# A change to a kernel

A Trainium2 kernel in Tile. Each change is traced through the code before it is run; then its result is given, and at the end why.

## The inputs

From the reference program:

~~~python
D_MODEL = 1024
BATCH = 1
SEQ = 512
DEPTH = 2
GRID_W = 64
CTX_LEN = 256
N_EVEN = (DEPTH + 1) // 2
N_ODD = DEPTH // 2
N_MOD = 6
NORM_EPS = 1e-6
W_A = D_MODEL // 2
HY_ORDER = 2
HY_SHORT = 3
HY_BANDS = 16
HY_EMB = 2 * HY_BANDS + 1
HY_FFN = 64
HY_TARGET = 1e-2
HY_FAST_PCT = 0.3
HY_SLOW_PCT = 1.5
W_B = D_MODEL // 2
SGU_GROUPS = 4
SGU_DH = W_B // SGU_GROUPS
CHUNK = 128
D_RNN = ((4 * D_MODEL // 3 + 127) // 128) * 128
RG_HEADS = 16
RG_DH = D_RNN // RG_HEADS
RG_CONV = 4
RG_C = 8.0
D_FF = ((8 * D_MODEL // 3 + 255) // 256) * 256
kernel_name = 'hybrid_hyena_sgu_rglru_dit_block'
~~~

The reference program's inputs, by name, type and shape:

~~~text
x: float32 [1, 512, 1024]
c: float32 [1, 1024]
ctx: float32 [1, 256, 1024]
c_ctx: float32 [1024]
w_ada: float32 [2, 1024, 6144]
b_ada: float32 [2, 6144]
norm_mix_g: float32 [2, 1024]
norm_ffn_g: float32 [2, 1024]
w_in_even: float32 [1, 1024, 2560]
w_out_even: float32 [1, 1024, 1024]
hy_conv_w: float32 [1, 3, 1536]
hy_conv_b: float32 [1, 1536]
hy_f1_w: float32 [1, 33, 64]
hy_f1_b: float32 [1, 64]
hy_f2_w: float32 [1, 64, 64]
hy_f2_b: float32 [1, 64]
hy_f3_w: float32 [1, 64, 2048]
hy_f3_b: float32 [1, 2048]
hy_sin_freq: float32 [1, 64]
hy_skip: float32 [1, 2, 512]
sgu_ln_g: float32 [1, 512]
sgu_w: float32 [1, 4, 128, 128]
sgu_b: float32 [1, 4, 128]
w_in_odd: float32 [1, 1024, 2816]
rg_conv_w: float32 [1, 4, 1408]
rg_conv_b: float32 [1, 1408]
rg_wa: float32 [1, 2, 16, 88, 88]
rg_ba: float32 [1, 2, 1408]
rg_wx: float32 [1, 2, 16, 88, 88]
rg_bx: float32 [1, 2, 1408]
rg_lam: float32 [1, 2, 1408]
w_out_odd: float32 [1, 1408, 1024]
w_ffn_in: float32 [2, 1024, 5632]
w_ffn_out: float32 [2, 2816, 1024]
final_norm_g: float32 [1024]
~~~

## The kernel

This version passes the check below. Parts that the changes do not touch are left out, as marked.

~~~python
import math
import numpy as np
import concourse.bass as bass
import concourse.tile as tile
from concourse import mybir
from concourse.masks import make_identity
F32 = mybir.dt.float32
F32R = mybir.dt.float32r
I32 = mybir.dt.int32
AF = mybir.ActivationFunctionType
ALU = mybir.AluOpType
PSUM = bass.MemoryType.PSUM
DRAM = bass.MemoryType.DRAM
P = 128
D = 1024
KD = D // P
LX = 512
LC = 256
T = LC + LX
DFF = 2816
NPAIR = DFF // P
DR = 1408
NR = DR // P
RDH = 88
NH = 16
EPS = 1e-6
MAGIC = 12582912.0
# ... lines 28 to 30 left out
def segs(t0, t1):
    return [(max(a, t0), min(b, t1), v) for a, b, v in ((0, LC, 1), (LC, T, 0)) if max(a, t0) < min(b, t1)]
def cols(x, a, b):
    if not isinstance(x, tuple):
        return x[:, a:b]
    return x[0][:, a:b] if b <= LC else x[1][:, a - LC:b - LC]
PCOLS = {}
# ... lines 38 to 43 left out
NPC = _n
def rg_pieces(j=None, h=None):
    r = []
    for a in range(NR) if j is None else [j]:
        for b in range(NH) if h is None else [h]:
            lo, hi = max(P * a, RDH * b), min(P * a + P, RDH * b + RDH)
            if lo < hi:
                r.append((a, b, lo - P * a, lo - RDH * b, hi - lo))
    return r
def linspace32(a, b, n):
    step = np.arange(n - 1, dtype=np.float32) / np.float32(n - 1)
    r = np.float32(a) * (np.float32(1) - step) + np.float32(b) * step
    return np.concatenate([r, np.array([b], np.float32)]).astype(np.float32)
def torder(L):
    return np.concatenate([np.arange(0, L, 2), np.arange(1, L, 2)])
def forder(L):
    return np.concatenate([np.arange(L // 2), np.arange(L - 1, L // 2 - 1, -1)])
def chunked(a):
    k = a.shape[0] // P
    return a.reshape(k, P, -1).transpose(1, 0, 2).reshape(P, -1)
def constants():
# ... lines 65 to 67 left out
    for L in (LX, LC):
# ... lines 69 to 73 left out
        o = torder(L)
        embs.append(emb[o])
        decs.append(dec[o])
    out["emb"] = np.ascontiguousarray(np.concatenate(embs, 0).T)
    out["dec"] = np.concatenate(decs, 0)
# ... lines 79 to 95 left out
def wtiles(w):
    k, m = w.shape[0] // P, w.shape[1] // P
    return np.ascontiguousarray(w.reshape(k, P, m, P).transpose(2, 1, 0, 3))
def layout(i):
# ... lines 100 to 135 left out
    a["mlp"] = mlp
    a.update(c)
    return a
def program(tc, A, out):
# ... lines 140 to 143 left out
    def op(name, side="left", **kw):
        cm = tc.tile_pool(name=name, bufs=1, side=side, **kw)
        opened.append(cm)
        return cm, cm.__enter__()
    def cl(cm):
        opened.remove(cm)
        cm.__exit__(None, None, None)
    _, cst = op("cst")
    _, wp = op("wp")
    W = {"pre": 0, "n": 0, "slots": [wp, wp, wp], "m": 0, "raw": [wp, wp, wp], "eng": (act, dve), "rg": False}
    _, ps = op("ps", space=PSUM)
    _, dr = op("dr", space=DRAM)
    cnt = [0]
    def nm(s):
        cnt[0] += 1
        return f"{s}_{cnt[0]}"
    def mmt():
        return ps.tile([P, 2, 512], F32, tag="mm", bufs=2, name=nm("mm"))
    def smt():
        return ps.tile([P, 512], F32, tag="sm", bufs=4, name=nm("sm"))
    prm = cst.tile([P, NPC], F32, name="prm")
    nc.sync.dma_start(prm, A["prm"])
    def pc(name):
        o, w = PCOLS[name]
        return prm[:, o:o + w]
    ident = cst.tile([P, P], F32, name="ident")
    make_identity(nc, ident)
    ones = cst.tile([P, 1], F32, name="ones")
    dve.memset(ones, 1.0)
    def load_w(src, n, rows=P):
        p_ = W["raw"][W["m"] % len(W["raw"])]
        W["m"] += 1
        raw = p_.tile([P, 1024], F32, tag="raw", bufs=W["raw"].count(p_), name=nm("raw"))
        if src is not None:
            nc.sync.dma_start(raw[:rows, :n], src)
        return raw
    def conv_w(raw, n, hi=None, lo=None, rows=P):
        if hi is None:
            p_ = W["slots"][W["n"] % len(W["slots"])]
            b_ = W["slots"].count(p_)
            W["n"] += 1
            hi = p_.tile([P, 1024], F32R, tag="whi", bufs=b_, name=nm("whi"))
            lo = p_.tile([P, 1024], F32R, tag="wlo", bufs=b_, name=nm("wlo"))
        h_, l_ = W["eng"]
        (h_.tensor_copy if h_ is not act else act.copy)(hi[:rows, :n], raw[:rows, :n])
        l_.tensor_sub(lo[:rows, :n], raw[:rows, :n], f(hi)[:rows, :n])
        return hi, lo
    def split_w(src, n, hi=None, lo=None, rows=P):
        with tc.high_priority(offset=W["pre"] if hi is None else 0):
            return conv_w(load_w(src, n, rows), n, hi, lo, rows)
    def split(hi, lo, src):
        act.copy(hi, src)
        dve.tensor_sub(lo, src, f(hi))
    def mm3(outs, terms):
        n = len(terms)
        for k, (wh, wl, xh, xl) in enumerate(terms):
            for pi, (w, x) in enumerate(((wh, xh), (wh, xl), (wl, xh))):
                for o, xx in zip(outs, x):
                    pe.matmul(o, w, xx, start=(k == 0 and pi == 0), stop=(k == n - 1 and pi == 2))
    def apply_w(w, ks, xhi, xlo, outs, cols):
        wh, wl = w
        mm3(outs, [(wh[:, k * P:(k + 1) * P], wl[:, k * P:(k + 1) * P],
                    [xhi[k][:, a:b] for a, b in cols], [xlo[k][:, a:b] for a, b in cols]) for k in ks])
    def linear(src, nk, xhi, xlo, outs, cols):
        apply_w(split_w(src, nk * P), range(nk), xhi, xlo, outs, cols)
    class Job:
        def __init__(self, src, nk, x, outs, w=None):
            self.w = w or split_w(src, nk * P)
            self.nk, self.x, self.outs, self.n = nk, x, outs, [0] * len(outs)
        def mm(self, b, k):
            wh, wl = self.w
            xh, xl = self.x(b, k)
            n = self.n[b]
            self.n[b] += 1
            for pi, (w, x) in enumerate(((wh, xh), (wh, xl), (wl, xh))):
                pe.matmul(self.outs[b], w[:, k * P:(k + 1) * P], x,
                          start=(n == 0 and pi == 0), stop=(n == self.nk - 1 and pi == 2))
    def blocks(hh, hl, cols):
        return lambda b, k: (hh[k][:, cols[b][0]:cols[b][1]], hl[k][:, cols[b][0]:cols[b][1]])
    def newton(pl, src, n, scale, eps, tag):
        v = pl.tile([P, n], F32, tag=tag + "v", name=nm("nv"))
        y = pl.tile([P, n], F32, tag=tag + "y", name=nm("ny"))
        t = pl.tile([P, n], F32, tag=tag + "t", name=nm("nt"))
# ... lines 227 to 231 left out
        for _ in range(3):
# ... lines 233 to 236 left out
    sct = cst.tile([P, KD, 32], F32, name="sct")
    dve.memset(sct, 0.0)
    mod = [[None] * 3, [None] * 3]
    ada = {"b": 3, "w": 1024}
    class Ada:
        def __init__(self, l, r):
            self.l, self.r, self.w = l, r, {}
        def load(self, k, slots=None):
            n = 512 if slots else ada["w"]
            for h in range(2048 // n):
                if slots:
                    w = hp.tile([P, n], F32, tag=slots[h], name=nm("ada"))
                else:
                    w = ada["p"].tile([P, n], F32, tag="ada", bufs=ada["b"], name=nm("ada"))
                c0 = 2048 * self.r + n * h
                nc.sync.dma_start(w, A["w_ada"][self.l, P * k:P * (k + 1), c0:c0 + n])
                for q in range(n // 512):
                    self.w[k, (n * h) // 512 + q] = w[:, 512 * q:512 * (q + 1)]
        def mm(self, k):
# ... lines 256 to 262 left out
            if k == KD - 1:
                sb = ada["p"].tile([P, 512], F32, tag="ada", bufs=ada["b"], name=nm("adas"))
# ... lines 265 to 268 left out
                m = cst.tile([P, 2, 16], F32, name=f"mod{l}{r}")
# ... lines 270 to 274 left out
        def steps(self):
            def step(k):
                def go():
                    self.load(k)
                    self.mm(k)
                return go
            return [step(k) for k in range(KD)]
    def ab(l, which):
        g = pc(f"mix_g{l}" if which == "mix" else f"ffn_g{l}")
        sc = mod[l][0][:, :, 8:16] if which == "mix" else mod[l][2][:, :, 0:8]
        sh = mod[l][0][:, :, 0:8] if which == "mix" else mod[l][1][:, :, 8:16]
        a = cst.tile([P, 2, 8], F32, name=f"A{l}{which}")
        for v in range(2):
            dve.scalar_tensor_tensor(a[:, v, :], sc[:, v, :], 1.0, g, op0=ALU.add, op1=ALU.mult)
        return a, sh
    class Norm:
        def __init__(self, pl, blks):
            self.pl, self.blks, self.s, self.b = pl, blks, {}, {}
        def sumsq(self, m, xm, b, late=True, alt=False):
            t0, t1 = self.blks[b]
            w = t1 - t0
            if m == 0:
                q = self.s[b] = self.pl.tile([P, 384 if b else 512], F32, tag=f"ssum{b}", name=nm("ssum"))[:, :w]
            else:
                q = self.pl.tile([P, 512], F32, tag=("sq", "ta")[m % 2 if alt else 0], bufs=2, name=nm("sq"))[:, :w]
            for s0, s1, _ in segs(t0, t1) if isinstance(xm, tuple) else [(t0, t1, 0)]:
                act.activation(q[:, s0 - t0:s1 - t0], cols(xm, s0, s1), AF.Square)
            if m:
                (dve if late else pool).tensor_add(self.s[b], self.s[b], q)
        def stats(self, b):
            t0, t1 = self.blks[b]
            n = (t1 - t0) // P
            pst = smt()
            for i in range(n):
                pe.matmul(pst[:, i:i + 1], self.s[b][:, P * i:P * (i + 1)], ones, start=True, stop=True)
            with tc.high_priority(offset=60):
                self.y = newton(self.pl, pst[:, 0:n], n, 1.0 / D, EPS, f"nr{b}")
        def bc(self, b):
            t0, t1 = self.blks[b]
            self.b[b] = smt()
            for i in range((t1 - t0) // P):
                pe.matmul(self.b[b][:, P * i:P * (i + 1)], self.y[:, i:i + 1].to_broadcast([P, P]), ident,
                          start=True, stop=True)
        def mods(self, l, which, xt, dst):
            self.a, self.sh = ab(l, which)
            self.x, self.dst = xt, dst
        def apply(self, b, k):
            t0, t1 = self.blks[b]
            self.ta = ta = self.pl.tile([P, 512], F32, tag="ta", bufs=2, name=nm("ta"))
# ... lines 324 to 348 left out
    def htiles(pl):
        hh = [pl.tile([P, T], F32R, tag=f"hh{k}", name=nm("hh")) for k in range(KD)]
        hl = [pl.tile([P, T], F32R, tag=f"hl{k}", name=nm("hl")) for k in range(KD)]
        return hh, hl
    def flat(m):
        return m.rearrange("p a b -> p (a b)")
    def outs0(m):
        m = flat(m)
        return [m[:, a:b] for a, b in BLK0]
    SEGC = [(0, LC), (LC, T)]
    HALF = [(0, 384), (384, 768)]
# ... lines 360 to 364 left out
    mlp = kf.tile([64, T + 131], F32, tag="K0", name="mlp")
# ... lines 366 to 368 left out
    ktc = kf.tile([P, 512], F32, name="ktc")
    x0 = [zb.tile([P, T], F32, tag=f"z{12 + k}", name=f"x0_{k}") for k in range(KD)]
    def sin_layer(dst, w, src, b):
        m = [smt()[0:64, 0:384] for _ in HALF]
        a = kf.tile([64, T], F32, tag="K1", name=nm("sa"))
        for i, (c0, c1) in enumerate(HALF):
            pe.matmul(m[i], w, src[:, c0:c1], start=True, stop=True)
        for i, (c0, c1) in enumerate(HALF):
            v = a[:, c0:c1]
            n = kf.tile([64, 384], F32, tag="pf", bufs=2, name=nm("sn"))
# ... lines 379 to 386 left out
    kth = [kf.tile([P, 1024], F32R, name=f"kth{i}") for i in range(2)]
    ktl = [kf.tile([P, 1024], F32R, name=f"ktl{i}") for i in range(2)]
    kdram = {}
    nfil = {}
    nfs = cst.tile([P, 16], F32, name="nfs")
    for s in "xc":
        for order in range(2):
            nfil[s, order] = 4 * len(nfil)
            for ft in range(4 if s == "x" else 2):
                kdram[s, order, ft] = dr.tile([P, 3, 512], F32, name=f"kd{s}{order}{ft}")
    EARLY = [True]
    late = []
    def store():
        while late:
            nc.sync.dma_start(*late.pop(0))
    class Spectrum:
        def __init__(self, L, order, half, slots=None):
            self.L, self.order, self.half, self.slots = L, order, half, slots
            self.s = "x" if L == LX else "c"
            self.c0 = 256 * half
            self.pm = []
        def tile(self, shape, tag, bufs, i, dt=F32):
            if self.slots:
                return hp.tile(shape, dt, tag=self.slots[i], name=nm(tag))
            return kf.tile(shape, dt, tag=tag, bufs=bufs, name=nm(tag))
        def load(self):
            self.load_f3w()
            self.load_dec()
        def load_f3w(self):
            self.f3w = self.tile([65, 2, 256], "f3w", 1, 0)
            nc.sync.dma_start(self.f3w, A["f3w"].rearrange("k (o d c) -> k o d c", o=2, d=2)[
                :, self.order, :, self.c0:self.c0 + 256])
        def load_dec(self):
            nt, base = self.L // P, 0 if self.L == LX else 4
            self.dec = []
            step = 2 if self.slots else nt
            for t in range(0, nt, step):
                d = self.tile([P, step, 256], "dec", 1, 1 + t // 2)
                nc.sync.dma_start(d, A["dec"].rearrange("(t p) c -> p t c", p=P)[
                    :, base + t:base + t + step, self.c0:self.c0 + 256])
                self.dec += [d[:, i:i + 1, :] for i in range(step)]
        fpm = None
        def prep(self):
            f3w = self.f3w
            self.fpm = self.tile([65, 2, 256], "fpm", 1, 3)
            eng = pool if EARLY[0] else dve
            eng.tensor_add(self.fpm[:, 0, :], f3w[:, 0, :], f3w[:, 1, :])
            eng.tensor_sub(self.fpm[:, 1, :], f3w[:, 0, :], f3w[:, 1, :])
        def taps(self, tts=None):
            L = self.L
# ... lines 437 to 439 left out
            if not self.pm:
                self.acc = kf.tile([P, 256], F32, tag="sqacc", bufs=2, name=nm("sqacc"))
            late = None
            for tt in tts or range(L // P):
                m = smt().rearrange("p (a b) -> p a b", a=2)
                pe.matmul(m, hd2[:, (base + tt) * P:(base + tt + 1) * P], self.fpm, start=True, stop=True)
                if L == LX:
                    pf = kf.tile([P, 2, 256], F32, tag="pf", bufs=2, name=nm("pf"))
                    lo = self.tile([P, 2, 256], "pl", 5, 4 + 2 * tt, F32R)
                    hi = self.tile([P, 2, 256], "ph", 5, 5 + 2 * tt, F32R)
                else:
                    pf = kf.tile([P, 2, 256], F32, tag="pl", bufs=5, name=nm("pf"))
# ... lines 452 to 457 left out
                if L == LX:
# ... lines 459 to 461 left out
                    late = lo, pf, f(hi)
                    self.pm.append([(hi[:, i, :], lo[:, i, :]) for i in range(2)])
                else:
                    self.pm.append([pf[:, i, :] for i in range(2)])
                q = kf.tile([P, 2, 256], F32, tag="q", bufs=1, name=nm("q"))
                act.activation(q, pf, AF.Square)
# ... lines 468 to 474 left out
        def ktile(self, i):
            if EARLY[0] and self.slots is None or self.pm and EARLY[0] and len(late) < 6:
                return wp.tile([P, 1024], F32, tag=("whi", "wlo")[i], bufs=3, name=nm("K"))[:, 0:768].rearrange(
                    "p (a b) -> p a b", a=3)
            return kf.tile([P, 3, 256], F32, tag=f"K{i}", bufs=1, name=nm("K"))
        def transform(self, fqs=None, norm=True):
            L, s, c0, pm = self.L, self.s, self.c0, self.pm
            nt, nf = L // P, L // 2 // P
            for fq in range(nf) if fqs is None else fqs:
# ... lines 484 to 507 left out
                for i in range(2):
                    act.mul(kt[i][:, 2, :], kt[i][:, 0, :], -1.0)
                    w = kdram[s, self.order, fq + i * nf][:, :, c0:c0 + 256], kt[i]
                    if EARLY[0]:
                        late.append(w)
                    else:
                        nc.gpsimd.dma_start(*w)
# ... lines 515 to 526 left out
    def load_x(k):
        nc.sync.dma_start(x0[k], A["xs"][k])
    def sums(k):
        for b in range(2):
            nrm.sumsq(k, x0[k], b, b == 1 or k > 5, True)
    hd2 = kf.tile([65, T], F32, tag="hd2", name="hd2")
# ... lines 533 to 594 left out
    nc.sync.dma_start(ktc, A["ktc"])
    wz = {16: conv_w(wzr[16], KD * P)}
    s10.taps([2, 3])
    ada0.mm(6)
    nrm.bc(0)
    wz[17] = conv_w(wzr[17], KD * P)
    ada0.mm(7)
    wz[18] = conv_w(wzr[18], KD * P)
    EARLY[0] = False
    hh, hl = htiles(hp)
# ... lines 605 to 610 left out
    def ztile(c):
        z[c] = (zb if c >= 12 else za).tile([P, T], F32, tag=f"z{c}", name=f"z{c}")
        return z[c]
    yh, yl = [None] * KD, [None] * KD
    def y_split(k, hi_slot, lo_slot, src):
        yh[k] = (zb if k >= 4 else za).tile([P, T], F32R, tag=hi_slot, name=f"yh{k}")
        yl[k] = (zb if k >= 4 else za).tile([P, T], F32R, tag=lo_slot, name=f"yl{k}")
        split(yh[k], yl[k], src)
    def gelu2(dst, segs_ps, pl):
        t = pl.tile([P, T], F32, tag="gl", bufs=1, name=nm("gl"))
        for pa, (c0, c1) in segs_ps:
            act.activation(t[:, c0:c1], pa, AF.Square)
        lo_, hi_ = segs_ps[0][1][0], segs_ps[-1][1][1]
        pool.tensor_scalar(t[:, lo_:hi_], t[:, lo_:hi_], 0.044715, 1.0, op0=ALU.mult, op1=ALU.add)
        for pa, (c0, c1) in segs_ps:
            dve.tensor_mul(t[:, c0:c1], t[:, c0:c1], pa)
        act.activation(t[:, lo_:hi_], t[:, lo_:hi_], AF.Tanh, scale=SQ2PI)
        for pa, (c0, c1) in segs_ps:
            dve.scalar_tensor_tensor(dst[:, c0:c1], t[:, c0:c1], 1.0, pa, op0=ALU.add, op1=ALU.mult)
    hcw, hcb = pc("hcw"), pc("hcb")
    def z_job(c):
        m = mmt()
        return Job(None, KD, blocks(hh, hl, BLK0), outs0(m), wz[c]), flat(m)
# ... lines 634 to 647 left out
    def z_chunk(c):
        m = mmt()
        apply_w(wz.pop(c, None) or split_w(A["wie"][c], KD * P), range(KD), hh, hl, outs0(m), BLK0)
        z_evac(c, flat(m))
    def sgu():
        vt = sg.tile([P, 6, 512], F32, name="vt")
        st = sg.tile([P, 6, 6], F32, name="bst")
        ag = sg.tile([P, 6, 2], F32, name="bag")
# ... lines 656 to 663 left out
        rh = sg.tile([P, 6], F32, name="rh")
# ... lines 665 to 668 left out
        for g in range(4):
            s = sg.tile([P, T], F32, tag="sgs", bufs=1, name=nm("sgs"))
# ... lines 671 to 688 left out
    for c, _, m in jobs:
        z_evac(c, m)
    wz[19] = conv_w(load_w(A["wie"][19], KD * P), KD * P,
                    *[ada["p"].tile([P, 1024], F32R, tag="ada", bufs=ada["b"], name=nm("w19")) for _ in range(2)])
# ... lines 693 to 708 left out
    sgw = sg.tile([P, 4, P], F32, name="sgw")
    sgb = sg.tile([P, 4, P], F32, name="sgb")
# ... lines 711 to 727 left out
    dtc = dtp.tile([P, 1024], F32, name="dtc")
    nc.sync.dma_start(dtc, A["dtc"])
    dth, dtl = [], []
    def load_dt(pl, i, raw=None):
        dth.append(pl.tile([P, 1024], F32R, name=f"dth{i}"))
        dtl.append(pl.tile([P, 1024], F32R, name=f"dtl{i}"))
        with tc.high_priority(offset=100):
            conv_w(raw or load_w(A["dt"][i], 1024), 1024, dth[i], dtl[i])
    skip = pc("skip")
    def fold_in(zt, s0, L):
        h = L // 2
        eo = (hc if L == LC else eop).tile([P, 2, h], F32, tag="eoc", bufs=2, name=nm("eoc"))
        a = zt[:, s0:s0 + h]
        b = zt[:, s0 + h:s0 + L][:, ::-1]
        pool.tensor_add(eo[:, 0, 0:h], a, b)
        pool.tensor_sub(eo[:, 1, 0:h], a, b)
        return eo
    def epilogue(order, c, pab, s0, L, s):
        h = L // 2
        pl = eop if L == LC else hy
        ev = pl.tile([P, 2, h], F32, tag="ev", bufs=1, name=nm("ev"))
        i = nfil[s, order] + c
        act.activation(ev, pab, AF.Copy, scale=nfy[:, i:i + 1])
        cv = pl.tile([P, L], F32, tag="cv", bufs=1, name=nm("cv"))
# ... lines 752 to 762 left out
    def prep_x(half):
        return [fold_in(z[2 * half + cc], LC, LX) for cc in range(2)]
    def fold_x(es, pl):
        eo = pl.tile([P, 2, 2, 512], F32R, tag="eo", bufs=1, name=nm("eo"))
        m = mmt()
        pt = [m[:, 0, :], m[:, 1, :]]
        for cc, e in enumerate(es):
            for tt in range(2):
                for q in range(2):
                    pe.transpose(pt[tt][:, q * 256 + cc * P:q * 256 + (cc + 1) * P], e[:, q, tt * P:(tt + 1) * P], ident)
        split(eo[:, 0], eo[:, 1], m)
        return eo
    def fwd_x(order, half, eo):
        ys = []
        for ft in range(4):
            k3 = hy.tile([P, 3, 256], F32, tag="kk", bufs=3, name=nm("kk"))
            nc.sync.dma_start(k3, kdram["x", order, ft][:, :, half * 256:(half + 1) * 256])
            pcs = smt().rearrange("p (a b) -> p a b", a=2)
            for q in range(2):
                sl = [slice(tt * 512 + ft * P, tt * 512 + (ft + 1) * P) for tt in range(2)]
                mm3([pcs[:, q, :]], [(dth[q][:, sl[tt]], dtl[q][:, sl[tt]],
                                      [eo[:, 0, tt, q * 256:(q + 1) * 256]],
                                      [eo[:, 1, tt, q * 256:(q + 1) * 256]]) for tt in range(2)])
            t1 = hy.tile([P, 2, 256], F32, tag="t1", bufs=2, name=nm("t1"))
            t2 = hy.tile([P, 2, 256], F32, tag="t2", bufs=2, name=nm("t2"))
            dve.tensor_mul(t1, k3[:, 0:2, :], pcs[:, 0:1, :].to_broadcast([P, 2, 256]))
            dve.tensor_mul(t2, k3[:, 1:3, :], pcs[:, 1:2, :].to_broadcast([P, 2, 256]))
            pool.tensor_add(t1, t1, t2)
            y = hy.tile([P, 2, 2, 256], F32R, tag="Y", bufs=4, name=nm("Y"))
            act.copy(y[:, 0], t1)
            (pool if ft % 2 else dve).tensor_sub(y[:, 1], t1, f(y[:, 0]))
            ys.append(y)
        return ys
    def inv_x(order, half, ys):
        for cc in range(2):
            pab = smt().rearrange("p (a b) -> p a b", a=2)
            cs = slice(cc * P, (cc + 1) * P)
            for q in range(2):
                mm3([pab[:, q, :]], [(ys[ft][:, 0, q, cs], ys[ft][:, 1, q, cs],
                                      [dth[2 + q][:, ft * 256:(ft + 1) * 256]],
                                      [dtl[2 + q][:, ft * 256:(ft + 1) * 256]]) for ft in range(4)])
            epilogue(order, 2 * half + cc, pab, LC, LX, "x")
    def fold_c():
        eo = hc.tile([P, 2, 512], F32, tag="eo", bufs=1, name=nm("eoC"))
        m = [smt(), smt()]
        for c in range(4):
            e = fold_in(z[c], 0, LC)
            for q in range(2):
                pe.transpose(m[q][:, c * P:(c + 1) * P], e[:, q, :], ident)
        for q in range(2):
            act.copy(eo[:, q], m[q])
        return eo
    def fwd_c(order, eo):
        ys = []
        for ft in range(2):
            y = hc.tile([P, 2, 512], F32, tag=f"YC{ft}", bufs=1, name=nm("YC"))
            m = [smt(), smt()]
            for q in range(2):
                pe.matmul(m[q], dtc[:, q * 256 + ft * P:q * 256 + (ft + 1) * P], eo[:, q, :], start=True, stop=True)
            for h in range(2):
                cs = slice(h * 256, h * 256 + 256)
                k3 = hc.tile([P, 3, 256], F32, tag="kk", bufs=1, name=nm("kkC"))
                nc.sync.dma_start(k3, kdram["c", order, ft][:, :, cs])
                t1 = hc.tile([P, 2, 256], F32, tag="t1", bufs=1, name=nm("t1"))
                t2 = hc.tile([P, 2, 256], F32, tag="t2", bufs=1, name=nm("t2"))
                for t, i in ((t1, 0), (t2, 1)):
                    dve.tensor_mul(t, k3[:, i:i + 2, :], m[i][:, cs].rearrange("p (a b) -> p a b", a=1).to_broadcast(
                        [P, 2, 256]))
                pool.tensor_add(y[:, :, cs], t1, t2)
            ys.append(y)
        return ys
    def inv_c(order, y, c):
        pab = smt()[:, 0:256].rearrange("p (a b) -> p a b", a=2)
        for q in range(2):
            for ft in range(2):
                pe.matmul(pab[:, q, :], y[ft][:, q, c * P:(c + 1) * P],
                          dtc[:, 512 + q * 256 + ft * P:512 + q * 256 + (ft + 1) * P],
                          start=(ft == 0), stop=(ft == 1))
        epilogue(order, c, pab, 0, LC, "c")
    z_chunk(4)
    yc = fwd_c(0, fold_c())
    z_chunk(5)
    z_chunk(6)
    z_chunk(7)
    for c in range(4):
        inv_c(0, yc, c)
    z_chunk(8)
    yc = fwd_c(1, fold_c())
    for i in range(2):
        load_dt(dtp, i)
    z_chunk(9)
    z_chunk(10)
    ex = fold_x(prep_x(0), eop)
    for c in range(3):
        inv_c(1, yc, c)
    dtr = [load_w(A["dt"][i], 1024) for i in range(2, 4)]
    z_chunk(11)
    inv_c(1, yc, 3)
    es = prep_x(1)
    cl(cm_hc)
    cl(cm_h)
    cm_hy, hy = op("hy")
    for i in range(2, 4):
        load_dt(hy, i, dtr[i - 2])
    y0 = fwd_x(0, 0, ex)
    ex = fold_x(es, hy)
    inv_x(0, 0, y0)
    es = prep_x(0)
    y1 = fwd_x(0, 1, ex)
    ex = fold_x(es, eop)
    inv_x(0, 1, y1)
    es = prep_x(1)
    y0 = fwd_x(1, 0, ex)
    ex = fold_x(es, hy)
    inv_x(1, 0, y0)
    y1 = fwd_x(1, 1, ex)
    inv_x(1, 1, y1)
    cl(cm_hy)
    cl(cm_eo)
    cl(cm_dt)
    _, wx = op("wx")
    W["slots"].append(wx)
    W["raw"].append(wx)
    W.update(n=0, m=0)
    s3 = wx.tile([P, 512], F32, name="s3")
    _, c2 = op("c2")
    _, xp = op("x")
    cm_xc, xc = op("xc")
    cm_ada, ada["p"] = op("adaB")
    ada["w"] = 512
    cm_nt, ntp = op("ntB")
    cm_g, gp = op("g0")
    xt = []
    for k in range(KD):
        t = xc.tile([P, LC], F32, name=f"xc_{k}"), xp.tile([P, LX], F32, name=f"x_{k}")
        nc.sync.dma_start(t[0], A["xs"][k, :, 0:LC])
        nc.sync.dma_start(t[1], A["xs"][k, :, LC:T])
        xt.append(t)
    def residual(m, mod_g, pa, blk):
        t0, t1 = blk
        for s0, s1, v in segs(t0, t1):
            x = cols(xt[m], s0, s1)
            dve.scalar_tensor_tensor(x, pa[:, s0 - t0:s1 - t0], mod_g[:, v, m:m + 1], x, op0=ALU.mult, op1=ALU.add)
    def out_proj(*a, **kw):
        for _ in out_units(*a, **kw):
            pass
    def out_units(src, ks, xhi, xlo, off, mod_g, blks, nr=None, early=0):
        n = len(ks)
        wide = 2 * n * P <= 1024
        held = {}
        def weights(m):
            if W["rg"]:
                W["eng"] = dve, pool
            if not wide:
                return split_w(src(m), n * P)
            if m % 2 == 0:
                with tc.high_priority(offset=W["pre"]):
                    raw = load_w(None, 0)
                    nc.sync.dma_start(raw[:, :2 * n * P].rearrange("p (m c) -> p m c", m=2),
                                      src(slice(m, m + 2)).rearrange("m p k c -> p m (k c)"))
                    held[m + 1] = conv_w(raw, 2 * n * P)
                return held[m + 1]
            return tuple(t[:, n * P:2 * n * P] for t in held[m])
        plan = [(m, b) for m in range(KD) for b in range(2)]
        h = 0 if wide else KD - 4
        if nr:
            plan = [(m, b) for m in range(h) for b in range(2)] + [(m, b) for b in range(2) for m in range(h, KD)]
        def unit(m, b, pa, part=slice(0, None)):
            t0, t1 = blks[b]
            wh, wl = held[m]
            for i, k in list(enumerate(ks))[part]:
                c = slice(k * P, (k + 1) * P)
                for pi, (w, x) in enumerate(((wh, xhi), (wh, xlo), (wl, xhi))):
                    pe.matmul(pa, w[:, c], x[k][:, t0 - off:t1 - off], start=(i == 0 and pi == 0),
                              stop=(i == n - 1 and pi == 2))
        begun = {}
        if early:
            for m, b in plan[:4]:
                if b == 0:
                    held[m] = weights(m)
                begun[m, b] = smt()[:, 0:blks[b][1] - blks[b][0]]
                unit(m, b, begun[m, b], slice(0, early))
        for m, b in plan:
            t0, t1 = blks[b]
            if (m, b) in begun:
                pa = begun[m, b]
                unit(m, b, pa, slice(early, None))
            else:
                if b == 0:
                    held[m] = weights(m)
                pa = smt()[:, 0:t1 - t0]
                unit(m, b, pa)
            residual(m, mod_g, pa, blks[b])
            if nr:
                nr.sumsq(m, xt[m], b, m > 4)
                if b == 1 and m == h:
                    nr.stats(0)
                if b == 1 and m == h + (4 if wide else 2):
                    nr.bc(0)
            yield
    FB0 = ((0, 384), (384, T))
    nrm = Norm(ntp, FB0)
    out_proj(lambda m: A["woe"][m], [4, 5, 6, 7, 0, 1, 2, 3], yh, yl, 0, mod[0][1][:, :, 0:8], FB0, nrm, 6)
    cl(cm_za)
    cl(cm_zb)
    def ffn(l, blks, nrm, ntp, gp, hf, slots, parts, fill, done, nblks):
        off, h = blks[0][0], blks[0][1] - blks[0][0]
        n = 2 * h
        KH = KD // 2
        n0, n1 = slice(0, h), slice(h, n)
        def gt(name, i, dt=F32R):
            return gp.tile([P, n], dt, tag=f"{name}{i}", name=nm(name))
        def two(pl, w, tag):
            return [pl.tile([P, w], F32R, tag=tag + x, name=nm(tag + x)) for x in "hl"]
        B1 = [two(hf, h, f"b{k}") for k in range(KD)]
        B22 = [two(hf, h, f"c{k}") for k in range(KH)]
        TT = [two(hf, 4 * h, f"t{k}") for k in range(KH)]
        tmp = [[gt(x, i) for x in ("gh", "gl")] for i in range(2)]
        def dst(b, k):
            if b == 0:
                return B1[k]
            if k >= KH:
                return B22[k - KH]
            return [t[:, (k % 2) * h:(k % 2 + 1) * h] for t in tmp[k // 2]]
        nrm.mods(l, "ffn", xt, dst)
        hv = {}
        def combine(k):
            r = k % KH
            if k < KH:
                hv[r] = gt("gh", 2 + r % 2, F32)
            v = hv[r]
            act.activation(v[:, n1] if k >= KH else v[:, n0], nrm.ta[:, n0], AF.Identity, bias=nrm.sh[:, 0, k:k + 1])
            if k < KH:
                return
            ta, tb = gt("gl", 2, F32), gt("gl", 3, F32)
            pool.tensor_sub(ta[:, n0], v[:, n0], f(B1[r][0]))
            dve.tensor_sub(tb[:, n0], v[:, n1], v[:, n0])
            pool.tensor_sub(ta[:, n0], ta[:, n0], f(B1[r][1]))
            pool.tensor_sub(ta[:, n1], v[:, n1], ta[:, n0])
            pool.tensor_sub(tb[:, n1], f(B1[k][0]), ta[:, n1])
            pool.tensor_add(tb[:, n1], tb[:, n1], f(B1[k][1]))
            th, tl = TT[r]
            split(th[:, 0:n], tl[:, 0:n], ta)
            split(th[:, n:2 * n], tl[:, n:2 * n], tb)
        def job(src, o):
            return Job(src, KD, dst, o)
        s = gp.tile([P, n], F32, name=nm("s"))
        def halves(m):
            return [m[:, 0, n0], m[:, 1, n0]]
        def post():
            if fill:
                fill.pop(0)()
        wi = A[f"wfi{l}"]
        mA, mB = mmt(), mmt()
        o1 = [smt()[:, n0] for _ in range(2)]
        order = [k for r in range(KH) for k in (r, r + KH)]
        nrm.start([job(wi[0], halves(mA)), job(wi[NPAIR], halves(mB)), job(wi[1], o1)], order, combine)
        def split_g(s, i):
            a, b = gt("gh", i), gt("gl", i)
            split(a, b, s)
            return a, b
        def plain(j, i):
            m = mB
            if j:
                m = mmt()
                jb = job(wi[NPAIR + 1], halves(m))
                for k in order:
                    for b in range(2):
                        jb.mm(b, k)
                for b in range(2):
                    act.activation(s[:, b * h:b * h + h], o1[b], AF.Silu)
            else:
                act.activation(s.rearrange("p (a b) -> p a b", a=2), mA[:, :, n0], AF.Silu)
            v = s.rearrange("p (a b) -> p a b", a=2)
            dve.tensor_mul(v, v, m[:, :, n0])
            return split_g(s, i)
        def seven(j, i):
            with tc.high_priority(offset=W["pre"]):
                ra, rb = load_w(wi[j], 1024), load_w(wi[NPAIR + j], 1024)
                a1, a2, b1, b2 = ra[:, 0:512], ra[:, 512:1024], rb[:, 0:512], rb[:, 512:1024]
                pool.tensor_sub(s3, a1, b1)
                pool.tensor_add(b1, b1, b2)
                wa = conv_w(ra, 1024)
                pool.tensor_sub(a1, b1, a1)
                pool.tensor_sub(a2, a2, a1)
                wb = conv_w(rb, 1024)
                w3 = conv_w(s3, 512)
                wc = conv_w(ra, 1024)
            mb = mmt()
            m1, m2, m6, m5, m7 = [smt()[:, n0] for _ in range(5)]
            m4, m3 = mb[:, 0, n0], mb[:, 1, n0]
            def prod(o, w, half, xs):
                for r in range(KH):
                    ws = slice((half * KH + r) * P, (half * KH + r + 1) * P)
                    xh, xl = xs(r)
                    for pi, (y, x) in enumerate(((w[0], xh), (w[0], xl), (w[1], xh))):
                        pe.matmul(o, y[:, ws], x, start=(r == 0 and pi == 0), stop=(r == KH - 1 and pi == 2))
            def T_(i_):
                return lambda r: [t[:, i_ * h:(i_ + 1) * h] for t in TT[r]]
            u = ntp.tile([P, 512], F32, tag="sq", bufs=2, name=nm("u"))[:, n0]
            v = ntp.tile([P, 512], F32, tag="ta", bufs=2, name=nm("v"))[:, n0]
            prod(m1, wa, 0, lambda r: B1[r])
            act.copy(u, m1)
            prod(m2, wa, 1, lambda r: B1[KH + r])
            dve.tensor_add(s[:, n0], u, m2)
            act.activation(s[:, n0], s[:, n0], AF.Silu)
            prod(m5, wb, 0, T_(0))
            act.copy(v, m5)
            prod(m4, wb, 1, T_(3))
            prod(m7, w3, 0, T_(2))
            prod(m6, wc, 0, T_(1))
            dve.tensor_add(u, u, m6)
            pool.tensor_add(s[:, n1], u, v)
            dve.tensor_add(u, u, m7)
            pool.tensor_add(v, v, u)
            prod(m3, wc, 1, lambda r: B22[r])
            dve.tensor_add(s[:, n1], s[:, n1], m3)
            act.activation(s[:, n1], s[:, n1], AF.Silu)
            dve.tensor_add(u, u, m4)
            dve.tensor_mul(s[:, n0], s[:, n0], u)
            dve.tensor_mul(s[:, n1], s[:, n1], v)
            return split_g(s, i)
        for p0, p1 in parts:
            gs = []
            for j in range(p0, p1):
                i = (j - p0 + (0 if p0 else 2)) % slots
                gs.append(plain(j, i) if j < 2 else seven(j, i))
                post()
            last = p1 == NPAIR
            if last:
                done()
            nr = Norm(ntp, nblks) if last else None
            out_proj(lambda m: A[f"wfo{l}"][m, :, p0:p1, :], range(p1 - p0), [a for a, _ in gs], [b for _, b in gs], off,
                     mod[l][2][:, :, 8:16], nblks if last else blks, nr)
        return nr
    lam = pc("lam")
    sp = [c2.tile([P, 22], F32, name=f"sp{i}") for i in range(5)]
    cq = c2.tile([P, 22], F32, name="cq")
    cq2 = c2.tile([P, 22], F32, name="cq2")
    hba = c2.tile([RDH, 64], F32, name="hba")
    nc.sync.dma_start(hba, A["hb"])
    zz, nn, rr, ee, ss = sp
    dve.tensor_scalar_mul(zz, lam, -1.0)
    dve.tensor_tensor(zz, zz, lam, op=ALU.min)
    dve.tensor_scalar(zz, zz, -100.0, None, op0=ALU.max)
    dve.tensor_scalar(nn, zz, 1.0 / math.log(2.0), MAGIC, op0=ALU.mult, op1=ALU.add)
    dve.tensor_scalar(nn, nn, MAGIC, -126.0, op0=ALU.subtract, op1=ALU.max)
    dve.scalar_tensor_tensor(rr, nn, -0.693359375, zz, op0=ALU.mult, op1=ALU.add)
    dve.scalar_tensor_tensor(rr, nn, 0.693359375 - math.log(2.0), rr, op0=ALU.mult, op1=ALU.add)
    dve.tensor_scalar(ee, rr, 1.0 / 5040.0, 1.0 / 720.0, op0=ALU.mult, op1=ALU.add)
    for cf in (1.0 / 120.0, 1.0 / 24.0, 1.0 / 6.0, 0.5, 1.0, 1.0):
        dve.tensor_mul(ee, ee, rr)
        dve.tensor_scalar(ee, ee, cf, None, op0=ALU.add)
    ni = c2.tile([P, 22], I32, name="ni")
    dve.tensor_scalar(nn, nn, 127.0, 8388608.0, op0=ALU.add, op1=ALU.mult)
    dve.tensor_copy(ni, nn)
    dve.tensor_mul(ee, ee, ni.bitcast(F32))
    dve.tensor_scalar(ss, ee, 2.0, None, op0=ALU.add)
    dve.reciprocal(ss, ss)
    dve.tensor_mul(ss, ss, ee)
    dve.tensor_mul(rr, ss, ss)
    dve.tensor_scalar(ee, rr, 2.0 / 15.0, 2.0 / 13.0, op0=ALU.mult, op1=ALU.add)
    for cf in (11.0, 9.0, 7.0, 5.0, 3.0, 1.0):
        dve.tensor_mul(ee, ee, rr)
        dve.tensor_scalar(ee, ee, 2.0 / cf, None, op0=ALU.add)
    dve.tensor_mul(ee, ee, ss)
    dve.tensor_scalar(zz, lam, -1.0, 0.0, op0=ALU.mult, op1=ALU.max)
    dve.tensor_add(ee, ee, zz)
    dve.tensor_scalar_mul(cq, ee, 2.0)
    dve.tensor_scalar_mul(cq2, ee, -4.0)
    dve.tensor_scalar_mul(hba, hba, 0.5)
    fill = Ada(1, 0).steps() + Ada(1, 1).steps() + Ada(1, 2).steps()
    cm_hf, hf = op("hf0")
    nrm = ffn(0, FB0, nrm, ntp, gp, hf, 4, [(0, 2)] + [(i, i + 4) for i in range(2, NPAIR, 4)], fill,
              lambda: cl(cm_hf), BLK0)
    for s in fill:
        s()
    cl(cm_g)
    cm_h, hp = op("h1", "right")
    hh, hl = htiles(hp)
    nrm.mods(1, "mix", xt, blocks(hh, hl, BLK0))
    g4 = c2.tile([P, 2, 8], F32, name="g4")
    dve.tensor_scalar_mul(g4, mod[1][1][:, :, 0:8], 0.25)
    rcw, rcb = pc("rcw"), pc("rcb")
    XL, HX, HW, TH = {}, {}, {}, {}
    def xl_job(j):
        m = [smt()[:, 0:LC], smt()]
        return Job(A["wio"][NR + j], KD, blocks(hh, hl, SEGC), m), m
    def xl_evac(j, ms):
        x = rg.tile([P, T], F32, tag="xl", bufs=4, name=nm("xl"))
        for m, (c0, c1) in zip(ms, SEGC):
            act.activation(x[:, c0:c1], m, AF.Identity, bias=rcb[:, j:j + 1], scale=rcw[:, 22 + j:23 + j])
        for m, (c0, c1) in zip(ms, SEGC):
            for kk, sh in ((0, -2), (1, -1), (3, 1)):
                w = rcw[:, kk * NR + j:kk * NR + j + 1]
                a, b = (c0 - sh, c1) if sh < 0 else (c0, c1 - sh)
                dve.scalar_tensor_tensor(x[:, a:b], m[:, a + sh - c0:b + sh - c0], w, x[:, a:b],
                                         op0=ALU.mult, op1=ALU.add)
        XL[j] = x
        for _, h, c0, h0, n in rg_pieces(j=j):
            if h not in HX:
                HX[h] = rg.tile([RDH, T], F32, tag="hx", bufs=2, name=nm("hx"))
            nc.sync.dma_start(HX[h][h0:h0 + n, :], x[c0:c0 + n, :])
    def xl_units(j):
        W["eng"] = act, dve
        job, m = xl_job(j)
        for k in range(KD):
            for b in range(2):
                job.mm(b, k)
            if k == KD - 1:
                xl_evac(j, m)
            yield
    PG = {}
    def pg_units(j):
        W["eng"] = dve, pool
        pg = smt()
        job = Job(A["wio"][j], KD, blocks(hh, hl, [(LC, T)]), [pg])
        for k in range(KD):
            job.mm(0, k)
            if k == KD - 1:
                PG[j] = pg
            yield
    def gate(pg):
        gt = yp.tile([P, LX], F32, tag="gt", bufs=1, name=nm("gt"))
        act.activation(gt, pg, AF.Square)
        pool.tensor_scalar(gt, gt, 0.044715, 1.0, op0=ALU.mult, op1=ALU.add)
        dve.tensor_mul(gt, gt, pg)
        act.activation(gt, gt, AF.Tanh, scale=SQ2PI)
        dve.scalar_tensor_tensor(gt, gt, 1.0, pg, op0=ALU.add, op1=ALU.mult)
        return gt
    jobs = []
    for j in range(2):
        mm_ = mmt()
        m = flat(mm_)
        jobs.append((Job(A["wio"][NR + j], KD, blocks(hh, hl, BLK0), outs0(mm_)), [m[:, a:b] for a, b in SEGC]))
    nrm.start([j for j, _ in jobs])
    cl(cm_nt)
    cl(cm_ada)
    cl(cm_xc)
    cm_y, yp = op("y")
    _, rg = op("rg", "right")
    cm_rg = opened[-1]
    for j in range(2):
        xl_evac(j, jobs[j][1])
    def h3(t):
        return t.rearrange("p (a b) -> p a b", a=2)
    def head_units(h):
        if h % 2 == 0:
            W["eng"] = act, dve
            HW[0] = split_w(A["rgw"][:, h // 2], 8 * RDH, rows=RDH)
        wh, wl = HW[0]
        x = HX.pop(h)
        xh = wx.tile([P, 1024], F32R, tag="whi", bufs=1, name=nm("xh"))[0:RDH, 0:T]
        xl = wx.tile([P, 1024], F32R, tag="wlo", bufs=1, name=nm("xlo"))[0:RDH, 0:T]
        split(xh, xl, x)
        for d in range(2):
            t = rg.tile([RDH, 2, T], F32, tag="tg", bufs=2, name=nm("tg"))
            for mi in range(2):
                m = mmt()
                c = (h % 2 * 4 + d * 2 + mi) * RDH
                mm3([m[0:RDH, 0, 0:384], m[0:RDH, 1, 0:384]],
                    [(wh[0:RDH, c:c + RDH], wl[0:RDH, c:c + RDH],
                      [xh[:, c0:c1] for c0, c1 in HALF], [xl[:, c0:c1] for c0, c1 in HALF])])
                b = 32 * mi + 16 * d + h
                act.activation(h3(t[:, mi, :]), m[0:RDH, :, 0:384], AF.Tanh, bias=hba[:, b:b + 1], scale=0.5)
                if mi == 0:
                    yield
            for j, _, c0, h0, n in rg_pieces(h=h):
                if (j, d) not in TH:
                    TH[j, d] = rg.tile([P, 2, T], F32, tag="th", bufs=4, name=nm("th"))
                nc.sync.dma_start(TH[j, d][c0:c0 + n], t[h0:h0 + n])
            yield
    def rg_chunk(j):
        x = XL.pop(j)
        gt = gate(PG.pop(j))
        tt = rg.tile([P, 2, T], F32, tag="T", bufs=1, name=nm("T"))
        pend = []
        for d in range(2):
            th = TH.pop((j, d))
            r, i = th[:, 0, :], th[:, 1, :]
            ci = 11 * d + j
            act.activation(tt[:, d], r, AF.Tanh, bias=cq[:, ci:ci + 1], scale=cq[:, ci:ci + 1])
            act.activation(r, r, AF.Exp, bias=cq2[:, ci:ci + 1], scale=cq2[:, ci:ci + 1])
            pool.tensor_scalar(r, r, 1.0, 1.0, op0=ALU.mult, op1=ALU.add)
            r1 = r
            a = rg.tile([P, T], F32, tag="a", bufs=2, name=nm("a"))
            dve.tensor_mul(a, r, tt[:, d])
            pool.tensor_scalar(a, a, -1.0, 1.0, op0=ALU.mult, op1=ALU.add)
            dve.scalar_tensor_tensor(i, i, 1.0, x, op0=ALU.add, op1=ALU.mult)
            pool.tensor_mul(i, i, r1)
            pend.append((r, i, a))
        act.activation(tt, tt, AF.Sqrt)
        hs = []
        for d, (r, i, a) in enumerate(pend):
            b = tt[:, d]
            dve.tensor_mul(b, b, i)
            h = r
            if d == 0:
                dve.tensor_tensor_scan(h, a, b, 0.0, op0=ALU.mult, op1=ALU.add)
            else:
                dve.tensor_tensor_scan(h[:, 0:LC][:, ::-1], a[:, 0:LC][:, ::-1], b[:, 0:LC][:, ::-1], 0.0,
                                       op0=ALU.mult, op1=ALU.add)
                dve.tensor_tensor_scan(h[:, LC:T][:, ::-1], a[:, LC:T][:, ::-1], b[:, LC:T][:, ::-1], h[:, 0:1],
                                       op0=ALU.mult, op1=ALU.add)
            hs.append(h)
        y = hs[0][:, LC:T]
        pool.tensor_add(y, y, hs[1][:, LC:T])
        pool.tensor_mul(y, y, gt)
        a = yp.tile([P, LX], F32R, tag="yh", bufs=5, name=nm("yh"))
        b = yp.tile([P, LX], F32R, tag="yl", bufs=5, name=nm("yl"))
        split(a, b, y)
        return a, b
    yh, yl = [], []
    def w_out(k0, k1, nr=None):
        return out_units(lambda m: A["woo"][m, :, k0:k1, :], range(k1 - k0), yh[k0:k1], yl[k0:k1], LC, g4, BLK1, nr)
    W["slots"].remove(wx)
    W["rg"] = True
    def mix(hs, fill, nf):
        hu = [u for h in hs for u in [h] * 4]
        done = 0
        gens = {h: head_units(h) for h in hs}
        for i, h in enumerate(hu):
            next(gens[h], None)
            while done < nf * (i + 1) // len(hu):
                next(fill, None)
                done += 1
        for h in hs:
            for _ in gens[h]:
                pass
        for _ in fill:
            pass
    def heads(j):
        return [h for h in range(NH) if P * j < RDH * (h + 1) and RDH * h < P * (j + 1)
                and (j == 0 or RDH * h >= P * j)]
    def chain(*gens):
        for g in gens:
            yield from g
    mix(heads(0), chain(xl_units(2), pg_units(0), pg_units(1)), 20)
    for j in range(NR):
        a, b = rg_chunk(j)
        yh.append(a)
        yl.append(b)
        gens, n = [], 0
        if j + 3 < NR:
            gens.append(xl_units(j + 3))
            n += 8
        if 0 < j + 1 < NR and j:
            gens.append(pg_units(j + 1))
            n += 8
        if j in (4, 7, 10):
            gens.append(w_out(j - 4, j - 1))
            n += 16
        hs = heads(j + 1) if j + 1 < NR else []
        mix(hs, chain(*gens), n)
    W["slots"].append(wx)
    W["rg"] = False
    W["eng"] = act, dve
    cl(cm_rg)
    cl(cm_h)
    cm_nt, ntp = op("ntD", "right")
    cm_g, gp = op("g1", "right")
    nrm = Norm(ntp, BLK1)
    for _ in w_out(9, NR, nrm):
        pass
    cl(cm_y)
    cm_hf, hf = op("hf1", "right")
    nrm = ffn(1, BLK1, nrm, ntp, gp, hf, 8, [(0, 2), (2, 10), (10, 18), (18, 22)], [], lambda: cl(cm_hf), BLK1)
    for b, (t0, t1) in enumerate(BLK1):
        if b:
            nrm.stats(b)
            nrm.bc(b)
        for k in range(KD):
            o = nrm.pl.tile([P, 256], F32, tag="o", bufs=4, name=nm("o"))
            dve.scalar_tensor_tensor(o, cols(xt[k], t0, t1), pc("fin_g")[:, k:k + 1], nrm.b[b][:, 0:256],
                                     op0=ALU.mult, op1=ALU.mult)
            nc.sync.dma_start(out[k, :, t0 - LC:t1 - LC], o)
    for cm in reversed(list(opened)):
        cl(cm)
def kernel(**inputs):
    import concourse.bacc as _bacc
    from concourse.bass_utils import run_bass_kernel_spmd as _run
    nc = _bacc.Bacc("TRN2", target_bir_lowering=False, num_devices=1)
    host = layout(inputs)
    arrays, A = {}, {}
    for name, a in host.items():
        arrays[f"in_{name}_dram"] = a
        A[name] = nc.dram_tensor(f"in_{name}_dram", a.shape, mybir.dt.from_np(a.dtype), kind="ExternalInput").ap()
    out = nc.dram_tensor("out_0_dram", (KD, P, LX), F32, kind="ExternalOutput").ap()
    with tile.TileContext(nc, schedule_with_timeline_sim=True) as tc:
        program(tc, A, out)
    r = _run(nc, [arrays], core_ids=[0])
    o = np.asarray(r.results[0]["out_0_dram"])
    return np.ascontiguousarray(o.reshape(D, LX).T)[None]
~~~

## The check

Each version is built for the chip and then run in the instruction-level simulator with its race detector on. The run must end, and the outputs must be finite and agree with the reference within bounds. A version can fail by a data race, a semaphore race, a deadlock, NaN or inf, wrong values, a read of memory that it has not written, or a refusal by the build. The simulator fills memory that was never written with NaN and refuses most reads of bytes that still belong to an earlier tile. Tile gives a tile its slot at its first write; tiles of one tag take their slots in the order in which the code first writes them, while other ready work may be reordered; a deadlock over slots is found when the kernel is built. The race detector takes semaphore waits and drains, with what follows from them, as order. Queue order serves between TensorE's matmuls and transposes, except in the row-tile case below; on another engine it does not order a compute instruction's write after an earlier compute instruction's read, whatever the distance. It also counts as data races, when nothing orders them, two engines on one PSUM bank and 32-partition quadrant, reads included; two matmuls from different row tiles of one tiling mode into one bank and quadrant; and two Pool instructions in which different Q7 cores both read or both write the same 16 partitions, the cores being counted from each operand's start partition. A wait on an engine's compute instruction covers its earlier compute instructions. Most reads of SBUF or PSUM bytes last written under another tensor's name are refused, padding included.

## Change 1, to the kernel above

~~~diff
--- before.py
+++ after.py
@@ -880,11 +880,6 @@
     cl(cm_hy)
     cl(cm_eo)
     cl(cm_dt)
-    _, wx = op("wx")
-    W["slots"].append(wx)
-    W["raw"].append(wx)
-    W.update(n=0, m=0)
-    s3 = wx.tile([P, 512], F32, name="s3")
     _, c2 = op("c2")
     _, xp = op("x")
     cm_xc, xc = op("xc")
@@ -1040,13 +1035,13 @@
             with tc.high_priority(offset=W["pre"]):
                 ra, rb = load_w(wi[j], 1024), load_w(wi[NPAIR + j], 1024)
                 a1, a2, b1, b2 = ra[:, 0:512], ra[:, 512:1024], rb[:, 0:512], rb[:, 512:1024]
-                pool.tensor_sub(s3, a1, b1)
                 pool.tensor_add(b1, b1, b2)
                 wa = conv_w(ra, 1024)
                 pool.tensor_sub(a1, b1, a1)
+                wb = conv_w(rb, 1024)
+                pool.tensor_sub(b1, b2, a1)
                 pool.tensor_sub(a2, a2, a1)
-                wb = conv_w(rb, 1024)
-                w3 = conv_w(s3, 512)
+                w3 = conv_w(b1, 512)
                 wc = conv_w(ra, 1024)
             mb = mmt()
             m1, m2, m6, m5, m7 = [smt()[:, n0] for _ in range(5)]
@@ -1199,6 +1194,9 @@
     cl(cm_nt)
     cl(cm_ada)
     cl(cm_xc)
+    _, wx = op("wx")
+    W["raw"].append(wx)
+    W.update(n=0, m=0)
     cm_y, yp = op("y")
     _, rg = op("rg", "right")
     cm_rg = opened[-1]
@@ -1275,7 +1273,6 @@
     yh, yl = [], []
     def w_out(k0, k1, nr=None):
         return out_units(lambda m: A["woo"][m, :, k0:k1, :], range(k1 - k0), yh[k0:k1], yl[k0:k1], LC, g4, BLK1, nr)
-    W["slots"].remove(wx)
     W["rg"] = True
     def mix(hs, fill, nf):
         hu = [u for h in hs for u in [h] * 4]
~~~

### Trace

1. The diff, hunk by hunk.
- Hunk 1: pool `wx`, tile `s3` and the appends to `W["slots"]` and `W["raw"]` leave the place before `c2`; the counter reset goes too.
- Hunk 2: in `seven`, the third weight is formed in `b1` (first half of `rb`, [128, 512] fp32) instead of `s3`; `wb` moves up.
- Hunk 3: `wx` opens after `cl(cm_xc)`, joins `W["raw"]` only; `n` and `m` reset.
- Hunk 4: `W["slots"].remove(wx)` goes.

2. Algebra of hunk 2, with capitals for loaded values. `b1 = B1+B2`; `wa = [A1, A2]`; `a1 = B1+B2-A1`; `wb = [B1+B2, B2]`; `b1 = B2-(B1+B2-A1) = A1-B1`; `a2 = A2-a1`; `w3 = A1-B1`; `wc = [a1, a2]`. The old `s3` held `A1-B1`, so the value agrees up to a few fp32 roundings. `conv_w(b1, 512)` reads `raw[:128, :512]`, the whole view. `pool.tensor_sub(b1, b2, a1)` has SBUF fp32 operands from partition 0, legal for GpSimd. It overwrites bytes read by `wb`'s `act.copy` and `tensor_sub`; all are accesses of the tile `rb`, so Tile places the waits. The data side closes.

3. Hunks 1 and 4 together on the list. `W["slots"]` stays `[wp, wp, wp]` until the kept `W["slots"].append(wx)` after the `rg_chunk` loop, so nothing needs removing. During the recurrent part the slots are three `wp`, as before. `head_units` uses `wx.tile(tag="whi", bufs=1)`, and `wx` is bound before it runs. Pool order on the left: `wx` opens after `cm_xc` closes, `y` opens above it, closes first, and `wx` closes at the end before `xp`. This is stack order. Layer-0 space shrinks by raw 4 KiB + whi 4 + wlo 4 + s3 2 = 14 KiB; later it is 2 KiB smaller.

4. The consequence for layer 0: from the `woe` projection through `ffn(0)` every `whi`/`wlo` tile has `bufs = W["slots"].count(wp) = 3`, where four slots existed. Lines 1 to 604 and 605 to 727 are partly left out; the printed ones change neither list. Raw has 3 slots too. How many weight pairs must be live at once at each user?

5. `woe` projection: `n = 8`, `wide = 2*8*128 = 2048 <= 1024` is false, `h = 8-4 = 4`. With `nr`, the plan is (0,0),(0,1),…,(3,1), then (4,0),(5,0),(6,0),(7,0),(4,1),(5,1),(6,1),(7,1). The early part holds m = 0, 1: two pairs, within three. Each m < 4 frees its pair after its b = 1 unit. For m = 4 to 7, `held[m] = weights(m)` runs at b = 0 and the pair is read again at (m,1). Call the slots by allocation order: m=4, 5, 6 fill the three `wp` slots. m=7 needs a fourth, which frees only after the last reader of pair 4, unit (4,1).

6. Can (4,1) run before (7,0)? Its matmuls depend on pair 4 and `yh`/`yl` only, so data would allow reordering. But each unit writes `pa = smt()`, tag `"sm"`, `bufs=4`, and tiles of one tag are first written in code order. The tile of (7,0) is first written by `pe.matmul(pa, w[:, c], ...)` reading pair 7; the tile of (4,1) comes after it. Cycle: first write of (4,1)'s PSUM tile waits for (7,0)'s first matmul; that waits for `act.copy(hi…)` of pair 7; that waits for a `whi` slot; pair 4 frees after (4,1), pair 5 after (5,1), pair 6 after (6,1), all later `"sm"` tiles. No slot can free, whatever the schedule. The constant `KD - 4` matches the four slots that the passing code had here.

7. Remaining users. `ffn(0)` start: three jobs, three pairs, fits. `seven` in layer 0: pairs `wa, wb, w3, wc` in that order, so `wc` needs `wa`'s slot. `wa` is read by `m1`, `m2`, the first two `"sm"` tiles written, independent of `wc`; it frees. Writes go m1, m2, m5, m7, m6: five tiles in four banks, with m1 freed by `act.copy(u, m1)`. No cycle, only a stall. Raw: `ra`, `rb` live, third spare.

8. Last part of `ffn(0)`: (18, 22), `n = 4`, `wide` true, `h = 0`; plan runs all b = 0 then b = 1. `weights` allocates at m = 0, 2, 4, 6: four pairs live until their b = 1 units. The same cycle occurs a second time. Layer 1's `ffn` and `w_out(9, NR, nrm)` come after the append and have four slots.

9. Weighing. Values, operands and space close in steps 2 and 3. The slot cycle of step 6 is certain given tag order and is met first, at the `woe` projection; step 8 repeats it. It should surface at build as a deadlock over slots.

Verdict before the run: it deadlocks (chance of passing: 4 in 100).

### Result

The version deadlocked.

~~~text
DeadlockException: Deadlock detected!
Tile ada_785_4790 (needed by I-4791, InstDMACopy from kernel.py::252) is waiting for a slot of tag 'ada' of pool 'adaB' (bufs=3); all of that tag's slots are held by ada_782_4784, ada_783_4786, ada_784_4788.
Tile whi_680_4164 (needed by I-4166, InstTensorCopy from kernel.py::188) is waiting for a slot of tag 'whi' of pool 'wp' (bufs=3); all of that tag's slots are held by whi_665_4053, whi_670_4090, whi_675_4127.
Tile raw_744_4456 (needed by I-4457, InstDMACopy from kernel.py::178) is waiting for a slot of tag 'raw' of pool 'wp' (bufs=3); all of that tag's slots are held by raw_679_4162, raw_738_4444, raw_741_4450.
If the tiles on a line above must be live at the same time, raise bufs= for their tag or give some of them another tag.
  line 1348, in kernel: with tile.TileContext(nc, schedule_with_timeline_sim=True) as tc:
~~~

## Trying a fix

Steps 6 and 8 found it: `whi_665`, `whi_670`, `whi_675` are pairs 4, 5, 6, `whi_680` is pair 7. `raw_679` feeds pair 7; the `ada` and remaining `raw` waits are likely downstream. The split `h` must follow the slot count, narrow and wide, keeping `wx` late.

~~~diff
--- before.py
+++ after.py
@@ -920,5 +920,5 @@
             return tuple(t[:, n * P:2 * n * P] for t in held[m])
         plan = [(m, b) for m in range(KD) for b in range(2)]
-        h = 0 if wide else KD - 4
+        h = KD - len(W["slots"]) * (2 if wide else 1)
         if nr:
             plan = [(m, b) for m in range(h) for b in range(2)] + [(m, b) for b in range(2) for m in range(h, KD)]
~~~

With three slots `h` is 5 for the `woe` projection and 2 for the wide part (18, 22), so three pairs are held in either tail; with four slots the old 4 and 0 return. `stats(0)` still follows all b = 0 units, and `bc(0)` falls at m = 7 or m = 6. No tile is added. The risk is a second slot cycle behind left-out `nrm.start` or in `seven`, or a rounding surprise in `w3`; both seem small. Chance of passing: 85 in 100.

The patched version passed the check.

The run confirms that the build finds an order with three slots in layer 0 and that the outputs agree in the simulator; the patched version was not run on a chip. It cures the fault: only the split of the plan changes, and no wait is written by hand. In the `woe` projection `bc(0)` now follows the last unit, (7,1), where one unit came after it before. A fourth slot in another pool would also remove this cycle, given room for it; that was not run. No run tested the wide case alone.

## Why change 1 failed

When all slots of its tag are held, a tile that needs a slot can be written only after the last use of a tile that holds one, and tiles of one tag are first written in code order. A plan that postpones the b = 1 units of `KD - h` values of m therefore needs a slot for each weight pair held. `KD - 4` encodes four; before the change `W["slots"].append(wx)` ahead of `c2` supplied the fourth. This plan has no valid order with three slots.

On a chip. The build stops while the instructions are being ordered, so no program exists and nothing reaches a chip.

The trace in hindsight. Steps 5 and 6 decided it: four pairs against three slots, with the order fixed by tag `"sm"`. Step 8's second cycle, in part (18, 22), was never reached by the failing build; the patched version lacks it, since `h = 2` there. That version keeps `seven` with three slots in layer 0, so its pass bears out step 2 in the simulator and step 7 at the build. Step 4 left aside unprinted lines, and `bufs=3` alone does not settle that doubt, as it counts `wp` only, which had three slots before the change too. The names do: the four `whi` tiles of the message lie five names apart (raw, whi, wlo, sm, sq), so they are successive, all in `wp`, where a fourth slot in another pool would have taken one of them. Step 7's `ffn(0)` start rested on the left-out `start`; the pass shows that it fits.

To carry over. When a change moves or removes a pool that lends slots to a shared tag, recount at every later user how many tiles of that tag are live at once, and check loop constants such as `KD - 4` that encode the old slot count.
